# A change to a kernel

A Trainium2 kernel in Tile. Each change is traced through the code before it is run; then its result is given, and at the end why.

## The inputs

From the reference program:

~~~python
D_MODEL = 1024
BATCH = 1
SEQ = 256
DEPTH = 2
D_FF = 2816
FFN_RESIDUAL_SCALE = 0.5
EPS = 1e-6
BLOCK_Q = 128
A_WIDTH = 512
A_CONV = 3
B_WIDTH = 512
B_CONV = 31
C_HEADS = 4
C_QK_DIM = 64
C_V_DIM = 2 * C_QK_DIM
C_QK_WIDTH = C_HEADS * 2 * C_QK_DIM
C_V_WIDTH = C_HEADS * C_V_DIM
D_HEADS = 8
D_HEAD_DIM = 64
D_WIDTH = D_HEADS * D_HEAD_DIM
N_BRANCHES = 4
IN_SPLITS = (A_WIDTH, A_WIDTH, A_WIDTH,
             2 * B_WIDTH,
             C_QK_WIDTH, C_QK_WIDTH, C_V_WIDTH,
             D_WIDTH, D_WIDTH, D_WIDTH, D_HEADS,
             N_BRANCHES * D_MODEL)
IN_WIDTH = sum(IN_SPLITS)
GRID_W = 64
ROPE_THETA = 10000.0
HEAD_DIM = 64
BLOCK = 128
WINDOW = 128
A_HEADS = 6
A_KV_HEADS = 2
B_HEADS = 6
B_KV_HEADS = 2
C_NOPE = 64
C_ROPE = 32
C_V = 64
C_Q_RANK = 192
C_KV_RANK = 128
A_W = A_HEADS * HEAD_DIM
A_KV_W = A_KV_HEADS * HEAD_DIM
B_W = B_HEADS * HEAD_DIM
B_KV_W = B_KV_HEADS * HEAD_DIM
C_W = C_HEADS * C_V
MIX_W = A_W + B_W + C_W
IN_COLS = 2656
def setup_inputs(seed=0):
    out = dict(first_inputs(seed))
    for name, value in second_inputs(seed + 1).items():
        if name != "x":
            out[name + "_2"] = value
    return out
def setup_inputs(seed=0):
    import zlib
    import numpy as np
    out = dict(_drawn_inputs(seed))
    spreads = {}
    factors = {'b_conv_b': 2.764,
     'b_ln_b': 5.746,
     'c_lam_k2': 8.0,
     'norm_g_2': 8.0,
     'a_q_norm_2': 8.0,
     'a_k_norm_2': 8.0,
     'b_sink_2': 8.0,
     'c_q_norm_2': 8.0,
     'c_kv_norm_2': 8.0,
     'final_g_2': 2.676}
    for name, (base, spread) in spreads.items():
        noise = np.random.default_rng([zlib.crc32(name.encode()), seed]).standard_normal(out[name].shape)
        drawn = base * np.exp(spread * noise) if base else spread * noise
        out[name] = __import__('jax').numpy.asarray(drawn.astype(out[name].dtype))
    for name, factor in factors.items():
        out[name] = (out[name] * factor).astype(out[name].dtype)
    return out
~~~

## The kernel

This version passes the check below. Parts that the changes do not touch are left out, as marked.

~~~python
import math
import concourse.bass as bass
import concourse.tile as tile
from concourse import mybir
from concourse._compat import with_exitstack
F32 = mybir.dt.float32
F32R = mybir.dt.float32r
BF16 = mybir.dt.bfloat16
AF = mybir.ActivationFunctionType
ALU = mybir.AluOpType
AX = mybir.AxisListType
PSUM = bass.MemoryType.PSUM
P = 128
DM = 1024
SEQ = 256
NTB = SEQ // P
KD = DM // P
DFF = 2816
DEPTH = 2
EPS = 1e-6
NEG = -1.0e30
BIG = 3.0e38
SUB_COLS = 1024
N_RAW = 4
N_SUB = 8
RATE = 0.8
WINDOW = 4
BRANCHES = ["a", "d", "b", "c"]
GATE_OFF = {"a": 5640, "b": 5640 + DM, "c": 5640 + 2 * DM, "d": 5640 + 3 * DM}
FF_PANELS = [(i * 512, 512) for i in range(DFF // 512)]
FF_LAST = (DFF // 512 * 512, DFF % 512)
MIX_PANELS = {
    "ac": (512, 512), "ax": (1024, 512), "ab": (0, 512), "bg": (2048, 512), "ba": (1536, 512),
    "dv": (5120, 512), "dq": (4096, 512), "dk": (4608, 512), "cq": (2560, 512), "ck": (3072, 512), "cv": (3584, 512),
}
TWO_PANELS = {
    "c1": (2048, 352), "aqk": (0, 512), "avg": (512, 512), "cg": (2400, 256), "bqk": (1024, 512), "bvg": (1536, 512),
}
OUT_ORDER = [6, 7, 0, 1, 2, 3, 4, 5]
class Stream:
    def __init__(self, nc, raw_p, sub_p):
        self.nc, self.raw_p, self.sub_p = nc, raw_p, sub_p
        self.subs = []
        self.first = {}
        self.chunks = {}
        self.raw = {}
        self.pair = {}
        self.next_raw = 0
        self.next_sub = 0
        self.used = 0
        self.free = 0
    def plan(self, key, parts, chunks, order=None):
        n = sum(c for _, c in parts)
        order = order or list(range(chunks))
        ks = 1 if order != sorted(order) else max(1, min(chunks, SUB_COLS // n))
        self.first[key] = (len(self.subs), ks)
        self.chunks[key] = chunks
        for i in range(0, chunks, ks):
            self.subs.append((parts, order[i], min(ks, chunks - i), n))
    def _load(self, j):
        parts, k0, ks, n = self.subs[j]
        t = self.raw_p.tile([P, SUB_COLS], F32, tag="raw", name="raw")
        v = t[:, : ks * n].rearrange("p (k n) -> p k n", n=n)
        c = 0
        for src, m in parts:
            rows = src[k0 * P : (k0 + ks) * P, :]
            self.nc.sync.dma_start(out=v[:, :, c : c + m], in_=rows.rearrange("(k p) n -> p k n", p=P))
            c += m
        self.raw[j] = t
    def load(self, upto):
        while self.next_raw <= min(upto, len(self.subs) - 1):
            self._load(self.next_raw)
            self.next_raw += 1
    def _split(self):
        j = self.next_sub
        self.next_sub += 1
        self.load(j + N_RAW - 1)
        _, _, ks, n = self.subs[j]
        src = self.raw.pop(j)[:, : ks * n]
        hi = self.sub_p.tile([P, SUB_COLS], F32R, tag="whi", name="whi")
        lo = self.sub_p.tile([P, SUB_COLS], F32R, tag="wlo", name="wlo")
        self.nc.scalar.copy(hi[:, : ks * n], src)
        self.nc.vector.tensor_tensor(out=lo[:, : ks * n], in0=src, in1=hi[:, : ks * n].bitcast(F32), op=ALU.subtract)
        self.pair[j] = (hi, lo)
    def ahead(self):
        while self.next_sub < min(self.free + N_SUB, len(self.subs)):
            self._split()
        self.free = self.used
    def get(self, key, k):
        f, ks = self.first[key]
        j = f + k // ks
        while self.next_sub <= j:
            self._split()
        n = self.subs[j][3]
        hi, lo = self.pair[j]
        o = (k % ks) * n
        return hi[:, o : o + n], lo[:, o : o + n]
    def done(self, key, k):
        f, ks = self.first[key]
        j = f + k // ks
        if (k + 1) % ks == 0 or k + 1 == self.chunks[key]:
            assert j == self.used
            self.pair.pop(j)
            self.used = j + 1
@with_exitstack
def encoder_kernel(ctx, tc, I, C, out, upto=None):
    nc = tc.nc
    V, S, G, T = nc.vector, nc.scalar, nc.gpsimd, nc.tensor
    def pool(name, bufs, space=None):
        if space is None:
            return ctx.enter_context(tc.tile_pool(name=name, bufs=bufs))
        return ctx.enter_context(tc.tile_pool(name=name, bufs=bufs, space=space))
    W = Stream(nc, pool("raw", N_RAW), pool("sub", N_SUB))
# ... lines 114 to 128 left out
    def t2(nm, w=512, dt=F32):
        return t2_p.tile([P, w], dt, tag="t2", name=nm)
    def small(nm, w=1):
        return s_p.tile([P, w], F32, tag=nm, name=nm)
    def tb(t):
        return slice(t * P, (t + 1) * P)
    def acc_ps(nm):
        return ps_acc.tile([P, 512], F32, tag="acc", name=nm)
    def mm_ps():
        return ps_mm.tile([P, 512], F32, tag="mm", name="mm")
    nhalf = c_p.tile([P, 8], F32, name="nhalf")
    V.memset(nhalf, -0.5)
    ident = c_p.tile([P, P], F32, name="ident")
    h = [h_p.tile([P, DM], F32, name=f"h{t}") for t in range(NTB)]
    def cols(w, c0, n):
        return (w[:, c0 : c0 + n], n)
    def plan_ffn(l, w):
        g, u, d = I[f"ffn{w}_w_gate"][l], I[f"ffn{w}_w_up"][l], I[f"ffn{w}_w_down"][l]
        for i, (c0, n) in enumerate(FF_PANELS):
            W.plan((l, w, "g", i), [cols(g, c0, n)], KD)
            W.plan((l, w, "u", i), [cols(u, c0, n)], KD)
        W.plan((l, w, "gu"), [cols(g, *FF_LAST), cols(u, *FF_LAST)], KD)
        W.plan((l, w, "d"), [cols(d, 0, DM)], DFF // P)
    for l in range(DEPTH):
        plan_ffn(l, 1)
        for nm, (c0, n) in MIX_PANELS.items():
            W.plan((l, "m", nm), [cols(I["w_in"][l], c0, n)], KD)
        for b in BRANCHES:
            for i in range(2):
                W.plan((l, "m", "g" + b, i), [cols(I["w_in"][l], GATE_OFF[b] + 512 * i, 512)], KD)
                W.plan((l, "m", "o" + b, i), [cols(I[b + "_w_out"][l], 512 * i, 512)], 4)
        W.plan((l, "m", "wo"), [cols(I["w_o"][l], 0, DM)], KD)
        plan_ffn(l, 2)
    for l in range(DEPTH):
        for nm, (c0, n) in TWO_PANELS.items():
            W.plan((l, "s", nm), [cols(I["w_in_2"][l], c0, n)], KD)
        W.plan((l, "s", "wo"), [cols(I["w_out_2"][l], 0, DM)], KD, order=OUT_ORDER)
    clock = [0]
    later = []
    work = []
    filler = []
    purse = [0.0]
    ready = set()
    def defer(fn, d=3):
        later.append((clock[0] + d, fn))
    def step(q, w):
        try:
            cost, d = next(w[2])
            w[0] = clock[0] + d
            return cost
        except StopIteration:
            q.remove(w)
            return 0.0
    def start(name, gens):
        work.extend([0, name, g] for g in gens)
    def slot():
        clock[0] += 1
        W.ahead()
        due = [x for x in later if x[0] <= clock[0]]
        later[:] = [x for x in later if x[0] > clock[0]]
        for _, fn in due:
            fn()
        purse[0] = min(purse[0] + RATE, 2 * RATE)
        for w in list(work[:WINDOW]):
            if purse[0] > 0 and w[0] <= clock[0]:
                purse[0] -= step(work, w)
        while filler and purse[0] > 0:
            purse[0] -= step(filler, filler[0])
    def finish(name):
        for q in (filler, work):
            while True:
                mine = [w for w in q if w[1] == name][:WINDOW]
                if not mine:
                    break
                for w in mine:
                    step(q, w)
    def flush():
        while later:
            later.pop(0)[1]()
    def bcast(src, n, pl, tag):
        t = pl.tile([P, n], F32, tag=tag, name=tag)
        nc.sync.dma_start(out=t, in_=src.partition_broadcast(P))
        return t
    def rpow(ms, w=1, tag="rstd", n=1.0, more=None):
        m = small(tag + "m", w)
        if more is not None:
            V.tensor_scalar(out=m, in0=ms, scalar1=more, scalar2=EPS, op0=ALU.add, op1=ALU.add)
        else:
            V.tensor_scalar(out=m, in0=ms, scalar1=1.0 / n, scalar2=EPS, op0=ALU.mult, op1=ALU.add)
        r = small(tag, w)
        G.tensor_tensor(out=r, in0=m, in1=nhalf[:, :w], op=ALU.pow)
        return r
    def sumsq(src, w, scale=1.0, acc=None):
        j = t2("junk", DM, BF16)
        if acc is None:
            acc = small("ss")
        S.activation(j[:, :w], src, AF.Square, scale=scale, accum_out=acc)
        return acc
    def tr_ps():
        return ps_tr.tile([P, 512], F32, tag="tr", name="tr")
    def tr(p, src, n=4, w=P):
        for i in range(n):
            T.transpose(p[:w, i * P : (i + 1) * P], src[:, i * w : (i + 1) * w], ident)
    def c3(p, n):
        return p[:, : n * P].rearrange("p (c t) -> p c t", t=P)
    def heads(x, nh):
        return x.rearrange("p (h d) -> p h d", h=nh)
    def split_ps(p, hi, lo, scale=None):
        if scale is None:
            S.copy(hi, p)
            V.tensor_tensor(out=lo, in0=p, in1=hi.bitcast(F32), op=ALU.subtract)
        else:
            S.activation(hi, p, AF.Copy if isinstance(scale, float) else AF.Identity, scale=scale)
            V.scalar_tensor_tensor(out=lo, in0=p, scalar=scale, in1=hi.bitcast(F32), op0=ALU.mult, op1=ALU.subtract)
    def pair8(nm):
        return [b8_p.tile([P, KD, SEQ], F32R, tag="b8", name=nm + x) for x in "hl"] + [set()]
    def pair4(nm):
        t = b8_p.tile([P, 2, 4, SEQ], F32R, tag="b8", name=nm)
        return [t[:, 0], t[:, 1], set()]
    def to_T(src, X, t, c0=0, n=4, scale=None):
        p = tr_ps()
        tr(p, src, n)
        split_ps(c3(p, n), X[0][:, c0 : c0 + n, tb(t)], X[1][:, c0 : c0 + n, tb(t)], scale)
        X[2].update((c, t) for c in range(c0, c0 + n))
    def to_T32(src, dst, t):
        p = tr_ps()
        tr(p, src, 4)
        S.copy(dst[:, :, tb(t)], c3(p, 4))
    def start_norm(gvec):
        gB = bcast(gvec, DM, g_p, "g")
        X = pair8("u")
        rs = {}
        def go(t, d):
            x = x4_p.tile([P, DM], F32, tag="x4", name="xg")
            for i in range(2):
                sl = slice(i * 512, (i + 1) * 512)
                V.tensor_tensor(out=x[:, sl], in0=h[t][:, sl], in1=gB[:, sl], op=ALU.mult)
                fn = lambda sl=sl, i=i: to_T(x[:, sl], X, t, c0=4 * i)
                if d:
                    defer(fn, d + i)
                else:
                    fn()
            rs[t] = rpow(sumsq(h[t], DM, scale=1.0 / 32), tag=f"rs{t}")
        return X, rs, go
    def first_norm(gvec):
        g8 = c_p.tile([KD, P], F32, name="g8")
        nc.sync.dma_start(out=g8, in_=gvec.rearrange("(k p) -> k p", p=P))
        nc.sync.dma_start(out=ident, in_=C["ident"])
        gT = c_p.tile([P, KD], F32, name="gT")
        X = pair8("u")
        rs = {}
        def prep():
            p = tr_ps()
            T.transpose(p[:, 0:KD], g8, ident[:KD, :KD])
            V.tensor_copy(gT, p[:, 0:KD])
        def go(t):
            for c0 in (0, 4):
                p = tr_ps()
                tr(p, h[t][:, c0 * P : (c0 + 4) * P])
                for c in range(4):
                    k = c0 + c
                    split_ps(p[:, tb(c)], X[0][:, k, tb(t)], X[1][:, k, tb(t)], gT[:, k : k + 1])
                    X[2].add((k, t))
            rs[t] = rpow(sumsq(h[t], DM, scale=1.0 / 32), tag=f"rs{t}")
        return X, rs, prep, go
    def start_final():
        gB = bcast(I["final_g_2"], DM, g_p, "g")
        def go(t, d):
            x = x4_p.tile([P, DM], F32, tag="x4", name="xf")
            ms = []
            for i in range(2):
                sl = slice(i * 512, (i + 1) * 512)
                V.tensor_tensor(out=x[:, sl], in0=h[t][:, sl], in1=gB[:, sl], op=ALU.mult)
                ms.append(sumsq(h[t][:, sl], 512, scale=1.0 / 32, acc=small(f"ss{i}")))
            r = rpow(ms[0], tag="fin", more=ms[1])
            for i in range(2):
                sl = slice(i * 512, (i + 1) * 512)
                if i == 0:
                    S.activation(x[:, sl], x[:, sl], AF.Identity, scale=r)
                else:
                    V.tensor_scalar(out=x[:, sl], in0=x[:, sl], scalar1=r, scalar2=None, op0=ALU.mult)
                (nc.sync if i == 0 else nc.scalar).dma_start(out=out[0, tb(t), sl], in_=x[:, sl])
        return None, None, go
    def mm3(outs, X, xk, t, key, k, first, last, extra=None):
        wh, wl = W.get(key, k)
        assert (xk, t) in X[2]
        c = 0
        cuts = []
        for o in outs:
            cuts.append((o, wh[:, c : c + o.shape[-1]], wl[:, c : c + o.shape[-1]]))
            c += o.shape[-1]
        if extra:
            cuts.append((extra[0], extra[1][:, xk], extra[2][:, xk]))
        for o, a, b in cuts:
            T.matmul(o, lhsT=X[0][:, xk, tb(t)], rhs=a, start=first, stop=False)
            T.matmul(o, lhsT=X[0][:, xk, tb(t)], rhs=b, start=False, stop=False)
        for o, a, _ in cuts:
            T.matmul(o, lhsT=X[1][:, xk, tb(t)], rhs=a, start=False, stop=last)
        if t == NTB - 1:
            W.done(key, k)
    def block(key, X, n, t, evac, nk=KD, extra=None):
        p = mm_ps()
        if extra:
            p2 = tr_ps()[:, : extra[0].shape[-1]]
        for k in range(nk):
            mm3([p[:, :n]], X, k, t, key, k, k == 0, k == nk - 1, (p2, *extra) if extra else None)
            if k % 2 == 1 and k < nk - 1:
                slot()
        evac(t, (p, p2) if extra else p)
        slot()
    def panels(jobs, X, nk=KD):
        for t in range(NTB):
            for key, n, evac in jobs:
                block(key, X, n, t, evac, nk)
    def panel(key, X, n, evac, nk=KD, extra=None):
        for t in range(NTB):
            block(key, X, n, t, evac, nk, extra)
    def wide(key, XK, nk, tail):
        acc = [[acc_ps("acc") for _ in range(2)] for t in range(NTB)]
        for k in range(nk - tail):
            for t in range(NTB):
                X, xk = XK(k)
                mm3(acc[t], X, xk, t, key, k, k == 0, k == nk - 1)
                slot()
        for t in range(NTB):
            for k in range(nk - tail, nk):
                X, xk = XK(k)
                mm3(acc[t], X, xk, t, key, k, k == 0, k == nk - 1)
                if k < nk - 1:
                    slot()
            yield t, acc[t]
            slot()
    def post(acc, t, gB, scale):
        ms = [sumsq(acc[i], 512, scale=1.0 / 32, acc=small(f"ss{i}")) for i in range(2)]
        r = rpow(ms[0], tag="post", more=ms[1])
        x = x4_p.tile([P, DM], F32, tag="x4", name="xp")
        for i in range(2):
            sl = slice(i * 512, (i + 1) * 512)
            V.scalar_tensor_tensor(out=x[:, sl], in0=acc[i], scalar=r, in1=gB[:, sl], op0=ALU.mult, op1=ALU.mult)
            V.scalar_tensor_tensor(out=h[t][:, sl], in0=x[:, sl], scalar=scale, in1=h[t][:, sl], op0=ALU.mult, op1=ALU.add)
    def sandwich(key, XK, nk, tail, pg, scale, nxt):
        state = nxt()
        for t, acc in wide(key, XK, nk, tail):
            post(acc, t, pg, scale)
            if state:
                state[2](t, 5)
        return state
    def ffn(l, w, U, rs, nxt):
        pg = bcast(I[f"ffn{w}_post_g"][l], DM, g_p, "g")
        H = [pair8("ht") for _ in range(3)]
        jobs = []
        for i, (c0, n) in enumerate(FF_PANELS):
            sg = {}
            def ev_g(t, p, sg=sg):
                sg[t] = t2("sg")
                S.activation(sg[t], p, AF.Silu, scale=rs[t])
            def ev_u(t, p, sg=sg, i=i):
                x = t2("hx")
                V.scalar_tensor_tensor(out=x, in0=p, scalar=rs[t], in1=sg[t], op0=ALU.mult, op1=ALU.mult)
                defer(lambda: to_T(x, H[i // 2], t, c0=4 * (i % 2)))
            jobs += [((l, w, "g", i), n, ev_g), ((l, w, "u", i), n, ev_u)]
        def ev_gu(t, p):
            x = t2("sgu")
            S.activation(x[:, :256], p[:, :256], AF.Silu, scale=rs[t])
            V.scalar_tensor_tensor(out=x[:, 256:], in0=p[:, 256:], scalar=rs[t], in1=x[:, :256], op0=ALU.mult, op1=ALU.mult)
            defer(lambda: to_T(x[:, 256:], H[2], t, c0=4, n=2), 4)
        n0 = 0 if (l, w) == (0, 1) else 2
        panels(jobs[:n0], U)
        for k, n, ev in jobs[n0:]:
            panel(k, U, n, ev)
        panel((l, w, "gu"), U, 512, ev_gu)
        return sandwich((l, w, "d"), lambda k: (H[k // KD], k % KD), DFF // P, 6, pg, 0.5, nxt)
    def mixer(l, U, rs, tab, nxt):
        lam_init = 0.8 - 0.6 * math.exp(-0.3 * l)
        def key(*a):
            return (l, "m") + a
        def scaled(dst, p, t):
            S.activation(dst, p, AF.Identity, scale=rs[t])
        pg = bcast(I["mix_post_g"][l], DM, g_p, "g")
        fb = bcast(I["d_forget_b"][l], 8, l_p, "fb")
        sub_g = l_p.tile([P, 1], F32, tag="subg", name="subg")
        nlam = l_p.tile([P, 1], F32, tag="nlam", name="nlam")
        cw = l_p.tile([P, 4, 37], F32, tag="cw", name="cw")
        hrs = {}
        rows = t2("rows")
        r0 = 0
        for src, n in ((I["b_conv_w"][l], 31), (I["b_conv_b"][l : l + 1], 1), (I["b_ln_g"][l : l + 1], 1), (I["b_ln_b"][l : l + 1], 1), (I["a_conv_w"][l], 3)):
            nc.sync.dma_start(out=rows[r0 : r0 + n, :], in_=src)
            r0 += n
        nc.sync.dma_start(out=sub_g, in_=I["c_subln_g"][l].rearrange("(p o) -> p o", o=1))
        lv = t2("lamv", 256).rearrange("p (i d) -> p i d", i=4)
        for i, nm in enumerate(("q1", "k1", "q2", "k2")):
            nc.sync.dma_start(out=lv[:, i, :], in_=I["c_lam_" + nm][l].partition_broadcast(P))
        def vectors():
            p = tr_ps()
            for c in range(4):
                T.transpose(p[:, c * P : c * P + 37], rows[:37, c * P : (c + 1) * P], ident[:37, :37])
            V.tensor_copy(cw, c3(p, 4)[:, :, 0:37])
            for t in range(NTB):
                hrs[t] = small(f"hrs{t}")
                V.tensor_scalar(out=hrs[t], in0=rs[t], scalar1=0.5, scalar2=None, op0=ALU.mult)
            V.tensor_scalar(out=sub_g, in0=sub_g, scalar1=1.0 - lam_init, scalar2=None, op0=ALU.mult)
            lj = t2("lamj", 64)
            ls2 = small("lams", 2)
            for i in range(2):
                V.tensor_tensor_reduce(lj, lv[:, 2 * i, :], lv[:, 2 * i + 1, :], 1.0, 0.0, ALU.mult, ALU.add, ls2[:, i : i + 1])
            return ls2
        st = {}
        yp = y_p.tile([P, 4, SEQ + 2], F32, tag="y", name="yp")
        G.memset(yp[:, :, 0:2], 0.0)
        def ev_ac(t, p):
            st["ac", t] = t2("ac")
            scaled(st["ac", t], p, t)
        def to_y(x, y, o, t):
            q = tr_ps()
            tr(q, x)
            S.copy(y[:, :, o + t * P : o + (t + 1) * P], c3(q, 4))
        def ev_ax(t, p):
            x = t2("pa")
            V.scalar_tensor_tensor(out=x, in0=p, scalar=rs[t], in1=st.pop(("ac", t)), op0=ALU.mult, op1=ALU.mult)
            defer(lambda: to_y(x, yp, 2, t))
        ca = x4_p.tile([P, 4, SEQ], F32, tag="x4", name="ca")
        def conv_a():
            for c in range(4):
                V.tensor_scalar(out=ca[:, c], in0=yp[:, c, 0:SEQ], scalar1=cw[:, c, 34:35], scalar2=None, op0=ALU.mult)
                for j in (1, 2):
                    V.scalar_tensor_tensor(out=ca[:, c], in0=yp[:, c, j : j + SEQ], scalar=cw[:, c, 34 + j : 35 + j], in1=ca[:, c], op0=ALU.mult, op1=ALU.add)
                yield 0.8, 0
        OT = {}
        def ev_ab(t, p):
            x = t2("ab")
            scaled(x, p, t)
            def fn():
                if t == 0:
                    finish("conv_a")
                    OT["a"] = pair4("at")
                q = tr_ps()
                tr(q, x)
                f = c3(t2("af"), 4)
                V.tensor_tensor(out=f, in0=c3(q, 4), in1=ca[:, :, tb(t)], op=ALU.mult)
                hi, lo = OT["a"][0][:, :, tb(t)], OT["a"][1][:, :, tb(t)]
                S.copy(hi, f)
                V.tensor_tensor(out=lo, in0=f, in1=hi.bitcast(F32), op=ALU.subtract)
                OT["a"][2].update((c, t) for c in range(4))
            defer(fn)
        panels([(key("ac"), 512, ev_ac), (key("ax"), 512, ev_ax)], U)
        ls2 = vectors()
        slot()
        start("conv_a", [conv_a()])
        panel(key("ab"), U, 512, ev_ab)
        slot()
        yb = y_p.tile([P, 4, SEQ + 30], F32, tag="y", name="yb")
        G.memset(yb[:, :, 0:30], 0.0)
        def ev_bg(t, p):
            st["bg", t] = t2("bg")
            S.activation(st["bg", t], p, AF.Sigmoid, scale=rs[t])
        def ev_ba(t, p):
            x = t2("ba")
            V.scalar_tensor_tensor(out=x, in0=p, scalar=rs[t], in1=st.pop(("bg", t)), op0=ALU.mult, op1=ALU.mult)
            defer(lambda: to_y(x, yb, 30, t))
        panel(key("bg"), U, 512, ev_bg)
        panel(key("ba"), U, 512, ev_ba)
        def conv_b():
            cb = x4_p.tile([P, 4, SEQ], F32, tag="x4", name="cb")
            for c in range(4):
                V.tensor_scalar(out=cb[:, c], in0=yb[:, c, 0:SEQ], scalar1=cw[:, c, 0:1], scalar2=cw[:, c, 31:32], op0=ALU.mult, op1=ALU.add)
                for j in range(1, 31):
                    V.scalar_tensor_tensor(out=cb[:, c], in0=yb[:, c, j : j + SEQ], scalar=cw[:, c, j : j + 1], in1=cb[:, c], op0=ALU.mult, op1=ALU.add)
                    yield 0.33, 0
            start("b", [norm_b(cb, t) for t in range(NTB)])
        def norm_b(cb, t):
            p = tr_ps()
            for c in range(4):
                T.transpose(p[:, c * P : (c + 1) * P], cb[:, c, tb(t)], ident)
            bs = small("bst", 6)
            V.bn_stats(out=bs, in_=p)
            mv = small("bmv", 2)
            V.bn_aggr(out=mv, in_=bs)
            r = rpow(mv[:, 1:2], tag="ln")
            x = t2("lnx")
            V.tensor_scalar(out=x, in0=p, scalar1=mv[:, 0:1], scalar2=r, op0=ALU.subtract, op1=ALU.mult)
            yield 1.4, 4
            q = tr_ps()
            tr(q, x)
            v = t2("lnv")
            for c in range(4):
                V.tensor_scalar(out=v[:, tb(c)], in0=q[:, tb(c)], scalar1=cw[:, c, 32:33], scalar2=cw[:, c, 33:34], op0=ALU.mult, op1=ALU.add)
            th = t2("lnt")
            S.activation(th, v, AF.Tanh, scale=0.5)
            if "b" not in OT:
                OT["b"] = pair4("bt")
            yield 0.8, 1
            V.scalar_tensor_tensor(out=v, in0=th, scalar=1.0, in1=v, op0=ALU.add, op1=ALU.mult)
            split_ps(c3(v, 4), OT["b"][0][:, :, tb(t)], OT["b"][1][:, :, tb(t)], 0.5)
            OT["b"][2].update((c, t) for c in range(4))
            yield 1.2, 1
        dcv = b8_p.tile([P, 2, NTB, 512], F32, tag="b8", name="dcv")
        dqk = b8_p.tile([P, 2, 4, SEQ], F32, tag="b8", name="dqk")
        T8 = b8_p.tile([P, 8, SEQ], F32, tag="b8", name="T8")
        diag = tab["mask"].unsqueeze(1).to_broadcast([P, 8, P])
        z8 = {}
        wf32 = l_p.tile([P, KD, 8], F32, tag="wf32", name="wf32")
        nc.sync.dma_start(out=wf32, in_=I["w_in"][l][:, 5632:5640].rearrange("(k p) n -> p k n", p=P))
        wf = l_p.tile([P, 2, KD, 8], F32R, tag="wf", name="wf")
        S.copy(wf[:, 0], wf32)
        V.tensor_tensor(out=wf[:, 1], in0=wf32, in1=wf[:, 0].bitcast(F32), op=ALU.subtract)
        def ev_dv(t, pp):
# ... lines 536 to 542 left out
            if t == 1:
# ... lines 544 to 546 left out
                V.tensor_scalar(out=nlam, in0=nlam, scalar1=-lam_init, scalar2=None, op0=ALU.add)
                for i in range(NTB):
                    S.activation(z8[i][1], z8[i][1], AF.Exp, scale=-1.0)
                for i in range(NTB):
                    z, lg = z8[i]
                    S.activation(lg, lg, AF.Ln, bias=1.0)
                    V.scalar_tensor_tensor(out=z, in0=z, scalar=0.0, in1=lg, op0=ALU.min, op1=ALU.subtract)
                defer(cums, 6)
        def cums():
            pc = tr_ps()
            T.matmul(pc[:8, 0:SEQ], lhsT=z8[0][0], rhs=tab["tri"], start=True, stop=False)
            T.matmul(pc[:8, P:SEQ], lhsT=z8[1][0], rhs=tab["tri"][:, 0:P], start=False, stop=True)
            c8 = t2("c8")
            S.activation(c8[:8, 0:SEQ], pc[:8, 0:SEQ], AF.Copy, scale=-8.0)
            scr = dram_p.tile([8, SEQ], F32, tag="scr", name="scr")
            nc.gpsimd.dma_start(out=scr, in_=c8[:8, 0:SEQ])
            nc.gpsimd.dma_start(out=T8, in_=scr.rearrange("h t -> (h t)").partition_broadcast(P).rearrange("p (h t) -> p h t", h=8))
            G.tensor_tensor(out=T8[:, :, P:SEQ], in0=T8[:, :, P:SEQ], in1=diag, op=ALU.add)
            defer(lambda: have.update(("T8", t) for t in range(NTB)), 6)
        have = set()
        def ev_T(dst, nm):
            def ev(t, p):
                x = t2("qk")
                scaled(x, p, t)
                def fn():
                    to_T32(x, dst, t)
                    have.add((nm, t))
                defer(fn)
            return ev
        def wait(*names):
            while not {(n, t) for n in names for t in range(NTB)} <= have:
                yield 0.0, 1
        panel(key("dv"), U, 512, ev_dv, extra=(wf[:, 0], wf[:, 1]))
        filler.append([0, "b", conv_b()])
        panel(key("dq"), U, 512, ev_T(dqk[:, 0], "dq"))
        panel(key("dk"), U, 512, ev_T(dqk[:, 1], "dk"))
        def logits(qk, pairs, qb, nk):
            L = [heads(acc_ps("L"), 2) for _ in range(2)]
            for j, c in enumerate(pairs):
                for i in range(2):
                    pr = slice(64 * i, 64 * i + 64)
                    T.matmul(L[i][:, j, :nk], lhsT=qk[pr, 0, c, tb(qb)], rhs=qk[pr, 1, c, 0:nk], start=True, stop=True)
            return L
        def soft(L, bias, e, nm, sm):
            V.tensor_tensor_reduce(e, L, bias, -0.125, BIG, ALU.add, ALU.min, nm)
            S.activation(e, e, AF.Exp, scale=-1.0, bias=nm, accum_out=sm)
        def attn_d(qb, cg, sh):
            yield from wait("dq", "dk", "T8")
            yield 0.0, 1
            nb = qb + 1
            nk = P * nb
            if cg == 0:
                if qb == 0:
                    G.tensor_tensor(out=T8[:, :, 0:P], in0=T8[:, :, 0:P], in1=diag, op=ALU.add)
                sh["sm"] = small(f"dsm{qb}", 8)
            sm = sh["sm"]
            L = logits(dqk, (cg, cg + 1), qb, nk)
            nm = small("dnm", 4)
            es = [heads(t2("de"), 2) for _ in range(2)]
            for j in range(2):
                for i in range(2):
                    hh = 2 * (cg + j) + i
                    soft(L[i][:, j, :nk], T8[:, hh, :nk], es[j][:, i, :nk], nm[:, 2 * j + i : 2 * j + i + 1], sm[:, hh : hh + 1])
            yield 0.7 * nb, 3
            eTs = []
            for j in range(2):
                pt = tr_ps()
                for i in range(2):
                    for kb in range(nb):
                        T.transpose(pt[:, tb(i * nb + kb)], es[j][:, i, tb(kb)], ident)
                eT = t2("det")
                S.copy(eT[:, : 2 * nk], pt[:, : 2 * nk])
                eTs.append(eT)
                yield 0.0, 1
            yield 0.0, 1
            if cg == 0:
                sh["o"] = acc_ps("do")
            o = sh["o"]
            for j in range(2):
                for i in range(2):
                    hh = 2 * (cg + j) + i
                    v = slice(hh * 64, (hh + 1) * 64)
                    for kb in range(nb):
                        T.matmul(o[:, v], lhsT=eTs[j][:, tb(i * nb + kb)], rhs=dcv[:, 0, kb, v], start=kb == 0, stop=kb == nb - 1)
            if cg == 0:
                return
            r = small("drs", 8)
            V.reciprocal(out=r, in_=sm)
            x = t2("dx")
            V.tensor_tensor(out=heads(x, 8), in0=heads(o, 8), in1=r.unsqueeze(2).to_broadcast([P, 8, 64]), op=ALU.mult)
            yield 0.7, 2
            if "d" not in OT:
                OT["d"] = pair4("dt")
            to_T(x, OT["d"], qb)
            yield 0.6, 1
        for qb in (1, 0):
            sh = {}
            start("d", [attn_d(qb, cg, sh) for cg in (0, 2)])
        cqk = b8_p.tile([P, 2, 4, SEQ], F32, tag="b8", name="cqk")
        panel(key("cq"), U, 512, ev_T(cqk[:, 0], "cq"))
        panel(key("ck"), U, 512, ev_T(cqk[:, 1], "ck"))
        def attn_c(qb, h0, sh):
            yield from wait("cq", "ck")
            yield 0.0, 1
            nb = qb + 1
            nk = P * nb
            L = logits(cqk, (h0, h0 + 1), qb, nk)
# ... lines 654 to 656 left out
            for j in range(2):
                for i in range(2):
                    n = slice(2 * j + i, 2 * j + i + 1)
                    soft(L[i][:, j, :nk], tab["alibi"][:, h0 + j, SEQ - nk :], es[j][:, i, :nk], nm[:, n], sm[:, n])
            yield 0.7 * nb, 1
            r = small("crs", 4)
            V.reciprocal(out=r, in_=sm)
            V.tensor_scalar(out=r[:, 1:4:2], in0=r[:, 1:4:2], scalar1=nlam, scalar2=None, op0=ALU.mult)
            for j in range(2):
                e = es[j]
                V.tensor_scalar(out=e[:, 0, :nk], in0=e[:, 0, :nk], scalar1=r[:, 2 * j : 2 * j + 1], scalar2=None, op0=ALU.mult)
                V.scalar_tensor_tensor(out=e[:, 0, :nk], in0=e[:, 1, :nk], scalar=r[:, 2 * j + 1 : 2 * j + 2], in1=e[:, 0, :nk], op0=ALU.mult, op1=ALU.add)
            yield 0.3 + 0.54 * nb, 2
            pt = tr_ps()
            for j in range(2):
# ... lines 672 to 674 left out
            S.copy(eT[:, : 2 * nk], pt[:, : 2 * nk])
            yield from wait("cv")
            yield 0.0, 2
            if h0 == 0:
                sh["o", qb] = acc_ps("co")
            o = sh["o", qb]
            for j in range(2):
                hs = tb(h0 + j)
                for kb in range(nb):
                    T.matmul(o[:, hs], lhsT=eT[:, tb(j * nb + kb)], rhs=dcv[:, 1, kb, hs], start=kb == 0, stop=kb == nb - 1)
            if h0 == 0:
                return
# ... lines 687 to 691 left out
            V.tensor_tensor(out=c3(x, 4), in0=c3(o, 4), in1=r.unsqueeze(2).to_broadcast([P, 4, P]), op=ALU.mult)
            yield 0.7, 3
            if "c" not in OT:
                OT["c"] = pair4("ct")
            to_T(x, OT["c"], qb, scale=sub_g)
            yield 0.6, 1
        sh_c = {}
        start("c", [attn_c(qb, h0, sh_c) for qb in range(2) for h0 in (0, 2)])
        def ev_cv(t, p):
            scaled(dcv[:, 1, t, :], p, t)
            have.add(("cv", t))
        panel(key("cv"), U, 512, ev_cv)
        M = None
        MT = None
        for b in BRANCHES:
            for i in range(2):
                sl = slice(512 * i, 512 * (i + 1))
                gt = {}
                def ev_gate(t, p):
                    gt[t] = t2("gate")
                    S.activation(gt[t], p, AF.Tanh, scale=hrs[t])
                def ev_out(t, p):
                    m = M[:, t, sl]
                    if b == BRANCHES[0]:
                        V.scalar_tensor_tensor(out=m, in0=gt[t], scalar=1.0, in1=p, op0=ALU.add, op1=ALU.mult)
                    else:
                        V.scalar_tensor_tensor(out=gt[t], in0=gt[t], scalar=1.0, in1=p, op0=ALU.add, op1=ALU.mult)
                        (V if b == BRANCHES[-1] else G).tensor_tensor(out=m, in0=m, in1=gt[t], op=ALU.add)
                    if b == BRANCHES[-1]:
                        defer(lambda m=m, i=i: to_T(m, MT, t, c0=4 * i, scale=0.5), 3)
                panel(key("g" + b, i), U, 512, ev_gate)
                if i == 0:
                    finish(b)
                if b == BRANCHES[0] and i == 0:
                    M = b8_p.tile([P, NTB, DM], F32, tag="b8", name="merged")
                if b == BRANCHES[-1] and i == 0:
                    MT = pair8("mt")
                panel(key("o" + b, i), OT[b], 512, ev_out, nk=4)
        return sandwich(key("wo"), lambda k: (MT, k), KD, 6, pg, 1.0, nxt)
    def second(l, U, rs, tab, nxt):
        def key(*a):
            return (l, "s") + a
        def scaled(dst, p, t):
            S.activation(dst, p, AF.Identity, scale=rs[t])
        lt = g_p.tile([P, DM], F32, tag="g", name="ltab")
        cg = lt[:, 0:256].rearrange("p (t i d) -> p t i d", t=NTB, i=2)
        sg = lt[:, 256:512].rearrange("p (t i d) -> p t i d", t=NTB, i=2)
        gqk = lt[:, 512:640].rearrange("p (i d) -> p i d", i=2)
        gc = lt[:, 640:960]
# ... lines 741 to 744 left out
        sk = l_p.tile([P, 6], F32, tag="sk", name="sk")
        nsk = l_p.tile([P, 6], F32, tag="nsk", name="nsk")
        nc.sync.dma_start(out=sk, in_=I["b_sink_2"][l].partition_broadcast(P))
        wu = y_p.tile([P, 1280], F32, tag="y", name="wu")
# ... lines 749 to 751 left out
        G.tensor_scalar(out=nsk, in0=sk, scalar1=-1.0, scalar2=None, op0=ALU.mult)
        for t in range(NTB):
            for i in range(2):
                G.tensor_tensor(out=cg[:, t, i], in0=tab["ax_cos"][:, t], in1=gqk[:, i], op=ALU.mult)
                gv = gqk[:, i].rearrange("p (g s w) -> p g s w", g=2, s=2)
                tv = tab["ax_sin"][:, t].rearrange("p (g s w) -> p g s w", g=2, s=2)
# ... lines 758 to 778 left out
        qk_s = [b8_p.tile([P, 8, SEQ], F32R, tag="b8", name="qks") for _ in range(2)]
        k_lo = [t2_p.tile([P, 2, SEQ], F32R, tag="t2", name="klo") for _ in range(2)]
        c_T = b8_p.tile([P, 2, 4, SEQ], F32, tag="b8", name="cT")
        vv = v_p.tile([P, NTB, 512], F32, tag="vv", name="vv")
        gg = b8_p.tile([P, NTB, DM], F32, tag="b8", name="gg")
        have = set()
        def ev_c1(t, p):
# ... lines 786 to 793 left out
            def up():
                q = tr_ps()
                T.transpose(q[:, 0:P], n[:, 0:P], ident)
                T.transpose(q[:64, P : 2 * P], n[:, P:192], ident)
                T.transpose(q[:, 2 * P : 3 * P], n[:, 192:320], ident)
                nT = t2("nT")
                V.tensor_copy(nT[:64, 0 : 3 * P], q[:64, 0 : 3 * P])
                V.tensor_copy(nT[64:P, 0:P], q[64:P, 0:P])
                V.tensor_copy(nT[64:P, 2 * P : 3 * P], q[64:P, 2 * P : 3 * P])
                defer(lambda: up2(nT), 3)
            def up2(nT):
                qp, kp = acc_ps("qp"), acc_ps("kp")
# ... lines 806 to 814 left out
                rope(kt[:, :, 64:96], heads(z[:, 320:352], 1), tab["ml_cos"][:, t], tab["ml_sin"][:, t], 1, 1)
                defer(lambda: fin(qt, kt), 5)
            def fin(qt, kt):
                for i, x in enumerate((qt, kt)):
                    q = tr_ps()
                    for hh in range(4):
                        T.transpose(q[:96, tb(hh)], x[:, hh, :], ident)
                    S.copy(c_T[:96, i, :, tb(t)], c3(q, 4)[:96])
                have.add(("c", t))
            defer(up, 6)
        def stack(p, qs, kl, t):
            A, B = slice(0, 64), slice(64, P)
            for g, (r, o) in enumerate(((A, B), (B, A))):
                S.copy(qs[r, 4 * g : 4 * g + 4, tb(t)], p[r])
                S.copy(qs[o, 4 * g + 3, tb(t)], p[r, 3])
                hi = qs[r, 4 * g : 4 * g + 4, tb(t)].bitcast(F32)
                V.tensor_tensor(out=qs[o, 4 * g : 4 * g + 3, tb(t)], in0=p[r, 0:3], in1=hi[:, 0:3], op=ALU.subtract)
                for x in (r, o):
                    V.tensor_tensor(out=kl[x, g, tb(t)], in0=p[r, 3], in1=hi[:, 3], op=ALU.subtract)
        def ev_qk(i):
            def ev(t, p):
                z = t2("zq")
                scaled(z, p, t)
                if i == 0:
# ... lines 839 to 843 left out
                    V.tensor_tensor(out=heads(z, 8), in0=heads(z, 8), in1=r.unsqueeze(2).to_broadcast([P, 8, 64]), op=ALU.mult)
                    tq, tk = (cg[:, t, 0], sg[:, t, 0]), (cg[:, t, 1], sg[:, t, 1])
                else:
                    tq = tk = (tab["r1_cos"][:, t], tab["r1_sin"][:, t])
# ... lines 848 to 851 left out
                def fin():
                    p = tr_ps()
                    tr(p, d, 4)
                    stack(c3(p, 4), qk_s[i], k_lo[i], t)
                    have.add(("ab"[i], t))
                defer(fin, 8 if i == 0 else 6)
            return ev
        def gate(t, p, o, n):
            th = t2("th")
            S.activation(th[:, :n], p, AF.Tanh, scale=hrs[t])
            V.scalar_tensor_tensor(out=gg[:, t, o : o + n], in0=th[:, :n], scalar=1.0, in1=p, op0=ALU.add, op1=ALU.mult)
        def ev_vg(i):
            def ev(t, p):
                scaled(vv[:, t, P * i : P * (i + 1)], p[:, 0:P], t)
                gate(t, p[:, P:512], 384 * i, 384)
                have.add(("ab"[i] + "v", t))
            return ev
        def ev_cg(t, p):
            gate(t, p[:, :256], 768, 256)
            have.add(("cv", t))
        O = []
        def attn(nm_, qb, banks, nh, sh, qk, scale, c0, vsl, mask=None, sink=False):
            while not {(nm_, 0), (nm_, 1)} <= have:
                yield 0.0, 1
            yield 0.0, 1
            if "sm" not in sh:
                sh["sm"] = small(nm_ + "sm", nh)
                sh["nm"] = small(nm_ + "nm", nh)
            sm, nm = sh["sm"], sh["nm"]
            L = [heads(acc_ps("L"), 2) for _ in banks]
            es = [heads(t2("e"), 2) for _ in banks]
            for i in range(len(banks[0])):
                for b in range(len(banks)):
                    q, ks = qk(banks[b][i])
                    for n, k in enumerate(ks):
                        T.matmul(L[b][:, i], lhsT=q[:, tb(qb)], rhs=k, start=n == 0, stop=n == len(ks) - 1)
            for b, hh in enumerate(banks):
                hs = slice(hh[0], hh[-1] + 1)
                if mask is None:
                    V.tensor_reduce(out=nm[:, hs], in_=L[b][:, : len(hh)], axis=AX.X, op=ALU.max, negate=True)
                    V.tensor_scalar(out=nm[:, hs], in0=nm[:, hs], scalar1=scale, scalar2=None, op0=ALU.mult)
                for i, x in enumerate(hh):
                    if mask is not None:
                        V.tensor_tensor_reduce(es[b][:, i], L[b][:, i], mask[:, qb], -scale, BIG, ALU.add, ALU.min, nm[:, x : x + 1])
                if sink:
                    V.tensor_tensor(out=nm[:, hs], in0=nm[:, hs], in1=nsk[:, hs], op=ALU.min)
                for i, x in enumerate(hh):
                    src, sc = (L[b][:, i], scale) if mask is None else (es[b][:, i], -1.0)
                    S.activation(es[b][:, i], src, AF.Exp, scale=sc, bias=nm[:, x : x + 1], accum_out=sm[:, x : x + 1])
            yield 0.7 * len(banks), 3
            eTs = []
            for b, hh in enumerate(banks):
# ... lines 904 to 909 left out
                V.tensor_copy(eT[:, : 2 * n * P], pt[:, : 2 * n * P])
                eTs.append(eT)
                yield 0.6, 1
            yield 0.0, 1
            while not {(nm_ + "v", 0), (nm_ + "v", 1)} <= have:
                yield 0.0, 1
            if "o" not in sh:
                sh["o"] = acc_ps("o")
# ... lines 918 to 936 left out
            V.tensor_tensor(out=heads(x[:, :n], nh), in0=heads(o[:, :n], nh), in1=r.unsqueeze(2).to_broadcast([P, nh, 64]), op=ALU.mult)
            V.scalar_tensor_tensor(out=x[:, :n], in0=x[:, :n], scalar=hrs[qb], in1=gg[:, qb, c0 * P : c0 * P + n], op0=ALU.mult, op1=ALU.mult)
            yield 1.2, 3
            if not O:
                O.extend(pair8("o"))
            to_T(x, O, qb, c0=c0, n=n // P)
            yield 0.6, 1
        def ab_qk(i):
            def qk(hh):
                g, j = divmod(hh, 3)
                return qk_s[i][:, 4 * g + j, :], (qk_s[i][:, 4 * g + 3, :], k_lo[i][:, g, :])
            return qk
        SIX = ([[0, 1]], [[2, 3]], [[4, 5]])
        def branch(nm_, groups, *a, **k):
            nh = sum(len(b) for g in groups for b in g)
            for qb in range(2):
                sh = {}
                start(nm_, [attn(nm_, qb, g, nh, sh, *a, **k) for g in groups])
        panels([(key("c1"), 352, ev_c1), (key("aqk"), 512, ev_qk(0))], U)
        branch("c", ([[0, 1]], [[2, 3]]), lambda hh: (c_T[:96, 0, hh, :], (c_T[:96, 1, hh, :],)), 96.0**-0.5, 6, lambda hh: 256 + 64 * hh)
        branch("a", SIX, ab_qk(0), 0.125, 0, lambda hh: 64 * (hh // 3))
        panel(key("avg"), U, 512, ev_vg(0))
        panel(key("cg"), U, 256, ev_cg)
        panel(key("bqk"), U, 512, ev_qk(1))
        branch("b", SIX, ab_qk(1), 0.125, 3, lambda hh: P + 64 * (hh // 3), mask=tab["win"], sink=True)
        panel(key("bvg"), U, 512, ev_vg(1))
        finish("c")
# ... lines 964 to 966 left out
        def outs(t, n0, n1):
            if n0 == 0:
                accs[t] = [mm_ps() if t == 0 else acc_ps("acc") for _ in range(2)]
            for n in range(n0, n1):
                mm3(accs[t], O, OUT_ORDER[n], t, key("wo"), n, n == 0, n == KD - 1)
                slot()
        for t in range(NTB):
            outs(t, 0, 5)
        finish("b")
        for t in range(NTB):
            if l == DEPTH - 1 and t == NTB - 1:
                for i in range(2):
                    for n in range(5, KD):
                        wh, wl = W.get(key("wo"), n)
                        k, sl = OUT_ORDER[n], slice(512 * i, 512 * (i + 1))
                        assert (k, t) in O[2]
                        T.matmul(accs[t][i], lhsT=O[0][:, k, tb(t)], rhs=wh[:, sl], start=False, stop=False)
                        T.matmul(accs[t][i], lhsT=O[0][:, k, tb(t)], rhs=wl[:, sl], start=False, stop=False)
                        T.matmul(accs[t][i], lhsT=O[1][:, k, tb(t)], rhs=wh[:, sl], start=False, stop=n == KD - 1)
                for n in range(5, KD):
                    W.done(key("wo"), n)
            else:
                outs(t, 5, KD)
            for i in range(2):
                sl = slice(512 * i, 512 * (i + 1))
                V.tensor_tensor(out=h[t][:, sl], in0=h[t][:, sl], in1=accs[t][i], op=ALU.add)
            if state:
                state[2](t, 3)
        return state
    def store():
        for t in range(NTB):
            nc.sync.dma_start(out=out[0, tb(t), :], in_=h[t])
    def tables(names, nm):
        ct = ct_p.tile([P, 1408], F32, tag="ctab", name=nm)
        o = 0
        for t_, k, n in names:
            tab[t_] = ct[:, o : o + k * n]
            nc.sync.dma_start(out=tab[t_], in_=C[t_])
            if k > 1:
                tab[t_] = tab[t_].rearrange("p (k n) -> p k n", k=k)
            o += k * n
    tab = {}
    def norm_of(nm, l):
        return lambda: start_norm(I[nm][l])
    stages = []
    for l in range(DEPTH):
# ... lines 1013 to 1056 left out
    def rope(pos, dim):
        inv = f(10000.0) ** (-np.arange(0, dim, 2, dtype=f) / f(dim))
        ang = pos.astype(f)[:, None] * inv[None, :].astype(f)
        c, s = np.cos(ang.astype(f)), np.sin(ang.astype(f))
        return np.concatenate([c, c], 1).astype(f), np.concatenate([-s, s], 1).astype(f)
    def lay(a):
        return np.ascontiguousarray(a.reshape(NTB, P, -1).transpose(1, 0, 2).reshape(P, -1)).astype(f)
# ... lines 1064 to 1073 left out
def kernel(**inputs):
# ... lines 1075 to 1081 left out
    def dram(name, a):
        a = _np.ascontiguousarray(a)
        arrays[name] = a
        return nc.dram_tensor(name, a.shape, _mybir.dt.from_np(a.dtype), kind="ExternalInput").ap()
# ... lines 1086 to 1088 left out
    out = nc.dram_tensor("out_0_dram", shape, _mybir.dt.from_np(_np.dtype("float32")), kind="ExternalOutput").ap()
# ... lines 1090 to 1094 left out
~~~

## The check

Each version is built for the chip and then run in the instruction-level simulator with its race detector on. The run must end, and the outputs must be finite and agree with the reference within bounds. A version can fail by a data race, a semaphore race, a deadlock, NaN or inf, wrong values, a read of memory that it has not written, or a refusal by the build. The simulator fills memory that was never written with NaN and refuses most reads of bytes that still belong to an earlier tile. Tile gives a tile its slot at its first write; tiles of one tag take their slots in the order in which the code first writes them, while other ready work may be reordered; a deadlock over slots is found when the kernel is built. The race detector takes semaphore waits and drains, with what follows from them, as order. Queue order serves between TensorE's matmuls and transposes, except in the row-tile case below; on another engine it does not order a compute instruction's write after an earlier compute instruction's read, whatever the distance. It also counts as data races, when nothing orders them, two engines on one PSUM bank and 32-partition quadrant, reads included; two matmuls from different row tiles of one tiling mode into one bank and quadrant; and two Pool instructions in which different Q7 cores both read or both write the same 16 partitions, the cores being counted from each operand's start partition. A wait on an engine's compute instruction covers its earlier compute instructions. Most reads of SBUF or PSUM bytes last written under another tensor's name are refused, padding included.

## Change 1, to the kernel above

~~~diff
--- before.py
+++ after.py
@@ -24,7 +24,7 @@
 N_RAW = 4
 N_SUB = 8
 RATE = 0.8
-WINDOW = 4
+WINDOW = 8
 BRANCHES = ["a", "d", "b", "c"]
 GATE_OFF = {"a": 5640, "b": 5640 + DM, "c": 5640 + 2 * DM, "d": 5640 + 3 * DM}
 FF_PANELS = [(i * 512, 512) for i in range(DFF // 512)]
@@ -169,7 +169,7 @@
     filler = []
     purse = [0.0]
     ready = set()
-    def defer(fn, d=3):
+    def defer(fn, d=4):
         later.append((clock[0] + d, fn))
     def step(q, w):
         try:
@@ -263,7 +263,9 @@
             for i in range(2):
                 sl = slice(i * 512, (i + 1) * 512)
                 V.tensor_tensor(out=x[:, sl], in0=h[t][:, sl], in1=gB[:, sl], op=ALU.mult)
-                fn = lambda sl=sl, i=i: to_T(x[:, sl], X, t, c0=4 * i)
+                def fn(sl=sl, i=i):
+                    with tc.high_priority():
+                        to_T(x[:, sl], X, t, c0=4 * i)
                 if d:
                     defer(fn, d + i)
                 else:
~~~

### Trace

**Step 1. Hunks in order.**
- Hunk 1: `WINDOW` 4 to 8. It alters how many generators `slot` and `finish` advance together, so it touches live tiles of tags `t2`, `tr` and `acc`.
- Hunk 2: the default of `defer` goes from 3 to 4. It touches every call without an explicit delay: the `hx` transposes in `ffn`, `to_y` for `yp` and `yb`, the deferred `fn` of `ev_ab`, `fn` in `ev_T`, and the handing on of `have`.
- Hunk 3: in `start_norm`, the lambda becomes a function that wraps `to_T` in `tc.high_priority()`. It touches one `tr` tile and parts of `X`.

**Step 2. Hunk 1, accumulator banks.** Can more generators hold too many `acc` tiles? `L` tiles are written and read within one step of `attn_d`, `attn_c` and `attn`. Only the `o` tiles live across yields.
- In the mixer, the four `attn_d` generators start after `dk`. Counting slots with cost 0.7*nb, they finish around the end of the `ck` panel, before `cq`/`ck` open the four `attn_c`. At most two `o` tiles meet two `L` tiles, so four banks are needed, which is what `wide` needs too.
- In `second`, `finish("b")` can now step up to six generators a round. The three of qb 0 stand ahead of qb 1, and the last of them reads `o` before `b10` takes its own. Two `accs`, one `o` and one `L` again make four.

No excess of `acc` shows in these schedules.

**Step 3. Hunk 1, `t2`.** In `second`, four `c` and four `a` generators now fit the window. `a` becomes ready about two slots before `c`, so roughly four `e` tiles of `a`, three of `c`, one `klo` and one `eT` can be live: about 9. The pool sizes are in lines 114 to 128, which are left out. A slot deadlock is possible but cannot be decided here.

**Step 4. Hunk 3.** Are `sl` and `i` still bound per iteration? Yes: `def fn(sl=sl, i=i)` takes defaults as the lambda did. `x`, `X` and `t` are closed over from `go`, as before. The writer of `x[:, sl]` precedes the transposes in code, so the data dependency survives a priority. First writes of tag `tr` keep code order. No wait is lost.

**Step 5. Hunk 2, `ffn`.** Does `mm3` meet a missing chunk? The last `u` evacuation is followed by the `gu` panel, with 4 slots per block and 8 in all, so a delay of 4 ends in time. The `gu` delay was already an explicit 4. `assert (xk, t) in X[2]` is met.

**Step 6. Hunk 2, `conv_a`.** `ev_ax` defers `to_y(x, yp, 2, t)`. Let the clock be N when block `ax`, t=1 evacuates.
- The closing `slot()` of `block` gives N+1.
- `ls2 = vectors()` and then `slot()` give N+2.
- `start("conv_a", [conv_a()])` appends with time 0.
- `panel(key("ab"), ...)`, k=1, calls `slot()`, giving N+3.

Before, `later` held `to_y` for N+3. `slot` runs due functions before it steps `work`, so the write of `yp[:, :, 130:258]` came first, with no margin. Now it is due at N+4. At N+3 the loop `for w in list(work[:WINDOW])` finds `conv_a` with w[0] = 0.

**Step 7. Does the purse or a wait hold `conv_a` back?** `filler` is still empty, because `conv_b` is appended after `dv`, and `work` was empty. The purse therefore stands at its cap of 1.6. `conv_a` has no wait on `yp`: its first statement is `V.tensor_scalar(out=ca[:, c], in0=yp[:, c, 0:SEQ], ...)`.

With c=0 it reads columns 0 to 255. Columns 0:2 come from the memset and 2:130 from `to_y` of t=0, while 130:256 have no writer yet. The taps j=1 and j=2 reach columns 256 and 257. Tile orders by the code traced so far, so the later `to_y` becomes a write after this read and cannot supply it. This is not a race, since both orders are fixed.

**Step 8. What lies there, and the other trips.** In layer 0 `yp` is the first printed tile of tag `y`, so its columns 130:258 were never written. The simulator holds NaN in them, and unless the read itself is refused they would flow into `ca[:, 0, 128:256]` and then `at`. The trip c=1 runs at N+4, after `to_y`, and is sound. So are c=2 and c=3.

For `conv_b`, `ba` is followed by the whole `dv` panel, so four slots are no trouble there. `attn_d` and `attn_c` check `have`, which for `dq`, `dk`, `cq` and `ck` is set inside the deferred function.

**Step 9. Weighing.** The early read in `conv_a` is certain on every schedule, because it is fixed in trace order. A slot deadlock over `t2` would be met earlier, at the build, but rests on unseen sizes. The forecast is a read of never-written memory in `yp`, which might surface as NaN on the way.

Verdict before the run: it reads memory that it has not written, or goes out of bounds (chance of passing: 4 in 100).

### Result

The version read memory that it had not written, or went out of bounds.

~~~text
RuntimeError: Attempt to read data for sbuf tensor yp_1678 (id: 308) accessed memory that's partially uninitialized
~~~

## Trying a fix

Steps 6 to 8 found it: the message's yp_1678 is the tile `yp`, left partly unwritten when `conv_a` reads c=0. Only this consumer lacks a guard or margin (`yb` has the whole `dv` panel), so `ev_ax` needs its old delay of 3.

~~~diff
--- before.py
+++ after.py
@@ -449,5 +449,5 @@
             x = t2("pa")
             V.scalar_tensor_tensor(out=x, in0=p, scalar=rs[t], in1=st.pop(("ac", t)), op0=ALU.mult, op1=ALU.mult)
-            defer(lambda: to_y(x, yp, 2, t))
+            defer(lambda: to_y(x, yp, 2, t), 3)
         ca = x4_p.tile([P, 4, SEQ], F32, tag="x4", name="ca")
         def conv_a():
~~~

With 3, the t=1 `to_y` is due at N+3, where `slot` runs due functions before it steps `conv_a`, so all 258 columns have writers first. The default of 4, `WINDOW = 8` and the priority stay. The failing version reached simulation, so its build met no slot deadlock; only two transposes move one slot earlier. A fault later in the run, hidden by the early stop, is the remaining risk. Chance of passing: 86 in 100.

The patched version passed the check.

The run confirms that `yp` is now filled before `conv_a` reads it; the patched version was not run on a chip. The patch cures the fault and gives up the longer delay at `ev_ax` alone. "needs its old delay of 3" is too strong: a wait in `conv_a` would do too. "only two transposes" is false: each layer moves two `to_y` calls, each with four transposes and a copy. The `high_priority` wrapper was not tested alone. "Only this consumer lacks a guard or margin" was judged on the printed `defer` calls; some parts of the kernel are left out, and for those only the passing run speaks.

## Why change 1 failed

The deciding rule comes from how Tile traces the code: a read must be traced after the writer that it needs, since Tile orders a read after the writes already traced and after no later one. Before the change, the equal due time and `slot` running due functions ahead of `work` protected these lines.

A chip would be harmed too (not run): the convolution would be issued before its data is copied in, and `ca[:, 0, 128:256]` would be computed from whatever bytes lay there.

The trace in hindsight. Steps 6 and 7 decided it, and hold: N+3 for the reader against N+4 for the writer, with no wait in `conv_a`. Recounted, the four slots per block, the range 130:258 and the affected 128:256 hold as well.

Step 3 rested on left-out pool sizes, and step 2 partly on an estimate of when the `attn_d` generators end and on left-out lines of `attn`. The result settles both doubts: the failing version was built and reached the simulator, so no slot deadlock over `t2` or `acc` was found. The patched version also keeps `WINDOW = 8` and passed. Step 4's reading of the `tc.high_priority()` wrapper is consistent with that pass.

To carry over. When a default delay of deferred writes grows, count slots from each such write to the first code that reads its tile, whether a generator step or not, and look for a readiness test there; `conv_a` had none and exactly zero slots of margin.
